# A change to a kernel

A Trainium2 kernel in raw Bass. Each change is traced through the code before it is run; then its result is given, and at the end why.

## The inputs

From the reference program:

~~~python
D_MODEL = 1024
BATCH = 1
SEQ = 256
DEPTH = 1
GRID_W = 64
CTX_LEN = 256
HEAD_DIM = 64
GLA_WIDTH = D_MODEL // 4
RWKV_WIDTH = D_MODEL // 4
SSD_WIDTH = D_MODEL - GLA_WIDTH - RWKV_WIDTH
GLA_HEADS = GLA_WIDTH // HEAD_DIM
GLA_DV = HEAD_DIM
GLA_DK = HEAD_DIM // 2
GLA_KEY_WIDTH = GLA_HEADS * GLA_DK
GLA_GATE_RANK = 16
GLA_GATE_TAU = 16.0
GLA_CHUNK = 16
RWKV_HEADS = RWKV_WIDTH // HEAD_DIM
RWKV_N = HEAD_DIM
RWKV_DECAY_RANK = 32
RWKV_A_RANK = 32
RWKV_GATE_RANK = 64
RWKV_DECAY_SCALE = 0.606531
RWKV_LN_EPS = 64e-5
SSD_HEADS = SSD_WIDTH // HEAD_DIM
SSD_P = HEAD_DIM
SSD_N = 128
SSD_GROUPS = 2
SSD_CONV = 4
SSD_CHUNK = 64
N_EXPERTS = 32
TOP_K = 4
D_FF = D_MODEL
SWIGLU_LIMIT = 7.0
SWIGLU_ALPHA = 1.702
NORM_EPS = 1e-6
GLA_COLS = 2 * GLA_KEY_WIDTH + 2 * GLA_WIDTH + 2 * GLA_GATE_RANK
RWKV_COLS = 3 * RWKV_WIDTH + 2 * RWKV_DECAY_RANK + RWKV_A_RANK + RWKV_GATE_RANK
SSD_XBC = SSD_WIDTH + 2 * SSD_GROUPS * SSD_N
IN_COLS = GLA_COLS + RWKV_COLS + SSD_COLS
~~~

The reference program's inputs, by name, type and shape:

~~~text
x: float32 [1, 256, 1024]
c: float32 [1, 1024]
ctx: float32 [1, 256, 1024]
c_ctx: float32 [1024]
w_ada: float32 [1, 1024, 6144]
b_ada: float32 [1, 6144]
norm1_g: float32 [1, 1024]
norm2_g: float32 [1, 1024]
w_in: float32 [1, 1024, 3280]
gla_gate_w: float32 [1, 2, 16, 128]
gla_gate_b: float32 [1, 2, 128]
gla_norm_g: float32 [1, 4, 64]
rw_mu: float32 [1, 2, 928]
rw_w0: float32 [1, 2, 256]
rw_w2: float32 [1, 2, 32, 256]
rw_a0: float32 [1, 256]
rw_a2: float32 [1, 32, 256]
rw_g2: float32 [1, 64, 256]
rw_kk: float32 [1, 256]
rw_ka: float32 [1, 256]
rw_rk: float32 [1, 4, 64]
rw_lnx_g: float32 [1, 4, 64]
rw_lnx_b: float32 [1, 4, 64]
ssd_conv_w: float32 [1, 4, 1024]
ssd_conv_b: float32 [1, 1024]
ssd_dt_bias: float32 [1, 2, 8]
ssd_a_log: float32 [1, 2, 8]
ssd_d: float32 [1, 8]
ssd_norm_g: float32 [1, 512]
w_out: float32 [1, 1024, 1024]
router_w: float32 [1, 1024, 32]
router_b: float32 [1, 32]
moe_w_gu: float32 [1, 32, 1024, 2048]
moe_b_gu: float32 [1, 32, 2048]
moe_w_down: float32 [1, 32, 1024, 1024]
moe_b_down: float32 [1, 32, 1024]
final_norm_g: float32 [1024]
~~~

## The kernel

This version passes the check below. Parts that the changes do not touch are left out, as marked.

~~~python
from contextlib import ExitStack
import concourse.bass as bass
import numpy as np
from concourse import mybir
from concourse.alu_op_type import AluOpType as ALU
F32 = mybir.dt.float32
I32 = mybir.dt.int32
ACT = mybir.ActivationFunctionType
P = 128
D, L, NT = 1024, 256, 512
KD = D // P
GRID_W = 64
DECAY = 0.606531
E, TOPK, FF, SLOTS = 32, 4, 1024, 64
EXTRA = L * TOPK // SLOTS
WORDS = 53152
LIMIT, ALPHA = 7.0, 1.702
EPS = 1e-6
NC_LEVELS = (64, 32, 16, 8, 4, 2, 1)
GLA0, RW0, SSD0, DT0 = 0, 800, 1728, 3264
(C_ID, C_TI, C_ONE, C_TIB, C_TX, C_TXB, C_BTI, C_BTX, C_BTIB, C_BTXB, C_HEAD) = range(11)
C_LEVEL = 11
C_DIAG2 = C_LEVEL + len(NC_LEVELS)
C_GBLK = C_DIAG2 + 1
C_IOTA = C_GBLK + 2
C_N = C_IOTA + 1
# ... lines 27 to 44 left out
    def __init__(self, table, full, free):
        self.full, self.free, self.at = full, free, {}
        fills, drains = [0] * len(full), [0] * len(full)
        for name, group, parts in table:
            fills[group] += 1
            self.at[name] = (group, fills[group], drains[group], drains[group] + parts)
            drains[group] += parts
        self.fills, self.drains = fills, drains
    def group(self, name):
        return self.at[name][0]
    def claim(self, pe, name):
        g, _, before, _ = self.at[name]
        if before > 0:
            pe.wait_ge(self.free[g], before)
    def filled(self, name, ins):
        ins.then_inc(self.full[self.at[name][0]], 1)
    def arrived(self, eng, name):
        g, value, _, _ = self.at[name]
        eng.wait_ge(self.full[g], value)
    def drained(self, name, ins):
        ins.then_inc(self.free[self.at[name][0]], 1)
    def partly(self, eng, name, parts):
        g, _, before, _ = self.at[name]
        eng.wait_ge(self.free[g], before + parts)
    def emptied(self, eng, name):
        g, _, _, after = self.at[name]
        eng.wait_ge(self.free[g], after)
PROJ = [
# ... lines 73 to 87 left out
W_GROUPS = [(SSD0 + 1024, 512, ("B", "C")), (SSD0 + 512, 512, ("xs0", "xs1")), (SSD0, 512, ("z0", "z1")),
            (0, 512, ("gq", "gv")), (512, 288, ("og", "lg")), (RW0, 512, ("rr", "rk")), (RW0 + 512, 416, ("rv", "low"))]
ADA_AFTER = (1, 1, 1, 1, 2, 1, 1, 0, 2, 1, 2, 1, 1, 1)
BUSY_STATE, BUSY_SOLVE, BUSY_TILE = 6, 4, 4
BWD_ORDER = [3, 2, 1, 0, 7, 6, 5, 4]
# ... lines 93 to 130 left out
def hybrid_block(nc, a):
    with ExitStack() as ctx:
        sem = lambda name: ctx.enter_context(nc.semaphore(name))
        arena = ctx.enter_context(nc.sbuf_tensor("arena", [P, WORDS], F32))
        ints = ctx.enter_context(nc.sbuf_tensor("ints", [P, 2 * EXTRA + 8], I32))
        PS = ctx.enter_context(nc.psum_tensor("PS", [P, 8, 512], F32))
        class Area:
            def __init__(self, start, end):
                self.at, self.end = start, end
            def take(self, *shape):
                n = int(np.prod(shape))
                ap = arena[:, self.at:self.at + n]
                self.at += n
                assert self.at <= self.end, (self.at, self.end, shape)
                if len(shape) == 2:
                    ap = ap.rearrange("p (a b) -> p a b", a=shape[0])
                if len(shape) == 3:
                    ap = ap.rearrange("p (a b c) -> p a b c", a=shape[0], b=shape[1])
                if len(shape) == 4:
                    ap = ap.rearrange("p (a b c d) -> p a b c d", a=shape[0], b=shape[1], c=shape[2])
                return ap
        keep = Area(0, WORDS)
        C = keep.take(C_N, P)
        pc = keep.take(162)
        w0b, gbb = keep.take(512), keep.take(256)
        dtb, alog, rbb = keep.take(16), keep.take(16), keep.take(E)
        W2A, gwb, g2w = keep.take(512), keep.take(256), keep.take(256)
        dtw, rtw = keep.take(KD, 16), keep.take(KD, E)
        csil = keep.take(KD, 32)
        modrow = keep.take(512)
        mod = keep.take(48, 2)
        A1, A2 = keep.take(KD, 2), keep.take(KD)
        small = keep.take(64)
        muc, dall, dcol = keep.take(8), keep.take(8), keep.take(4)
        xT, cat = keep.take(KD, L), keep.take(KD, L)
        slots = [None] * 14
        for s in (2, 3, 4, 5, 0, 1):
            slots[s] = keep.take(2048)
        big0 = keep.at - 4096
        u_area = Area(keep.at, WORDS)
        rT, lowT, sgT = u_area.take(2, L), u_area.take(NT), u_area.take(L)
        kT, vT = u_area.take(2, NT), u_area.take(2, NT)
        after_rwkv_inputs = u_area.at
        KQ, gkc, gvT, gog, lgT = u_area.take(2, L), u_area.take(L), u_area.take(2, NT), u_area.take(2, L), u_area.take(NT)
        sz, xsT, BT, CT = u_area.take(4, L), u_area.take(4, NT), u_area.take(2, NT), u_area.take(2, L)
        scratch0 = u_area.at
        xtok, hT = None, None
        tail = Area(WORDS - 8192, WORDS)
        xtok, hT = tail.take(4, D), tail.take(KD, NT)
        for s in range(2):
            slots[12 + s] = hT.rearrange("p k t -> p (k t)")[:, 2048 * s:2048 * s + 2048]
        sa = Area(scratch0, WORDS - 8192)
        prow = sa.take(2, P)
        diagR = sa.take(4, P)
        sb_ = Area(scratch0, WORDS - 8192 + 4096)
        xtk, Btok = sb_.take(4, 512), sb_.take(2, 256)
        dtk = sb_.take(4, 16)
        adt, wct, cumc = sb_.take(4, 16), sb_.take(2, 16), sb_.take(4, 16)
        dtmp = sb_.take(3, 64)
        ea = sb_.take(16)
        xw = sb_.take(2, 2, 512)
        Sst = sb_.take(2, 512)
        scF, scB = sb_.take(2, 3, P), sb_.take(2, 3, P)
        eD, EI, CI, WD = sb_.take(2, 768), sb_.take(2, 512), sb_.take(2, 512), sb_.take(2, 768)
        ssq = sb_.take(4, L)
        gz = sb_.take(4, 256)
        gzt = ssq
        gp = Area(big0 - 8192, big0 - 4096)
        gE, gkt, gkw = gp.take(2, 256), gp.take(2, P), gp.take(2, 256)
        gvk = gp.take(4, 256)
        gSt = gp.take(2, 256)
        gcum, qI = gp.take(2, L), gp.take(2, L)
        gs_ = Area(scratch0, WORDS - 8192 + 4096)
        lv, lk = gs_.take(2, 512), gs_.take(2, 512)
        att = gs_.take(4, 2, L)
        gO, gsq = gs_.take(2, L), gs_.take(2, L)
        RWKV_WORDS = 22560
        ra = Area(WORDS - RWKV_WORDS, WORDS)
        assert WORDS - RWKV_WORDS >= after_rwkv_inputs
        low = Area(big0, big0 + 4096)
        TT = [low.take(4, 4, P) for _ in range(2)]
        rp = Area(big0 - 4096, big0)
        lw = rp.take(4, 512)
        kk, ba = rp.take(2, NT), rp.take(2, NT)
        ktmp = [TT[0].rearrange("p a b c -> p (a b c)")[:, 1024 * i:1024 * i + 1024].rearrange("p (a b) -> p a b", a=2) for i in range(2)]
        BVs = [ra.take(4, 256) for _ in range(2)]
        mb = [ra.take(2, 4, P) for _ in range(2)]
        mk = [ra.take(4, P) for _ in range(2)]
        bm = [ra.take(4, P) for _ in range(2)]
        XX = [ra.take(4, 2, P) for _ in range(2)]
        bt = [ra.take(4, 512) for _ in range(2)]
        Us = [ra.take(2, 256) for _ in range(2)]
        RH = [ra.take(256) for _ in range(2)]
        assert ra.at >= gs_.at
        al = [ra.take(2, NT) for _ in range(2)]
        rho = [ra.take(2, L) for _ in range(2)]
        be = [ra.take(2, P) for _ in range(2)]
        ka = [ra.take(2, P) for _ in range(2)]
        eb = [ra.take(3, 2, P) for _ in range(2)]
        Vt = ra.take(4, 256)
        ST = [ra.take(2, P) for _ in range(2)]
        wc = [ra.take(2, 8) for _ in range(2)]
        oT, bon, rgt = ra.take(2, L), ra.take(2, L), ra.take(2, L)
        assert ra.at == WORDS
        osq = XX[0].rearrange("p a b c -> p (a b c)")[:, 0:512]
        WM = [eb[d].rearrange("p a b c -> p (a b c)")[:, 0:512].rearrange("p (i c e) -> p i c e", i=2, c=2) for d in range(2)]
        bon_tmp = eb[0].rearrange("p a b c -> p (a b c)")[:, 0:512]
        ma = Area(big0 + 4096, WORDS)
        for s in range(6, 12):
            slots[s] = ma.take(2048)
        h2T = ma.take(KD, L)
        h2k, xk = ma.take(2, D), ma.take(2, D)
        m5r, fgr = ma.take(D), ma.take(D)
        hg, actT = ma.take(KD, SLOTS), ma.take(4, 2, SLOTS)
        glu_at = ma.at
        glu, lin, sgm, act_ = ma.take(512), ma.take(512), ma.take(512), ma.take(512)
        ye = ma.take(512)
        sel, selw = ma.take(2, SLOTS), ma.take(2, 2, SLOTS)
        SW = ma.take(L)
        bgrow = ma.take(2 * FF)
        this_e = ma.take(SLOTS)
        gates, spos = ma.take(2, E), ma.take(2, E)
        lgt = ma.take(2, E)
        rt1, rt2, rt3, rt4 = ma.take(2, E), ma.take(2, E), ma.take(2, E), ma.take(2, E)
        top8 = ma.take(2, 8)
        gT = ma.take(L)
        ibase = ma.take(E + EXTRA)
        cand, onehot = ma.take(4), ma.take(EXTRA)
        r2 = ma.take(L)
        msk3 = ma.take(2, 96)
        sq2 = cat.rearrange("p k t -> p (k t)")
        dg = ma.take(16, P)
        bdn = arena[:, glu_at:glu_at + D]
        full = [sem(f"pair_full{g}") for g in range(4)]
        free = [sem(f"pair_free{g}") for g in range(4)]
        R = Rounds(round_table(), full, free)
        consts_in, rows_in, x_in, mats_in = sem("consts_in"), sem("rows_in"), sem("x_in"), sem("mats_in")
        late_in = sem("late_in")
        zeroed = sem("zeroed")
        slot_full = [sem(f"slot_full{s}") for s in range(14)]
        slot_free = [sem(f"slot_free{s}") for s in range(14)]
        named = lambda names: [sem(n) for n in names.split()]
        vec_step, act_step, moe_vec = named("vec_step act_step moe_vec")
        pool_step, kk_norm = named("pool_step kk_norm")
        silu_c, squares1, var1, std1, diag_ready, mod_ready = named("silu_c squares1 var1 std1 diag_ready mod_ready")
        conv_init, conv_silu = named("conv_init conv_silu")
        dt_abs, dt_exp, dt_ready, ctx_w, xw_ready = named("dt_abs dt_exp dt_ready ctx_w xw_ready")
        E_ready, w_ready, ssq_ready, sn_std = named("E_ready w_ready ssq_ready sn_std")
        gz_abs, gz_exp, g_ready, gkw_ready, qi_exp, qi_ready = named("gz_abs gz_exp g_ready gkw_ready qi_exp qi_ready")
        lv_arg, lv_exp, lk_ready, gsq_ready, gn_std, gla_done = named("lv_arg lv_exp lk_ready gsq_ready gn_std gla_done")
        rw_tanh, rz_sig, lw_ready, kk_sq, kk_std, rw_pre, gate_sig = named(
            "rw_tanh rz_sig lw_ready kk_sq kk_std rw_pre gate_sig")
        rw_in, osq_ready, o_std, cat_ready = named("rw_in osq_ready o_std cat_ready")
        st_ready = [sem(f"st_ready{d}") for d in range(2)]
        wm_ready = [sem(f"wm_ready{d}") for d in range(2)]
        x2_sq, dg_ready, n2_std, h2_scaled, h2_ready = named("x2_sq dg_ready n2_std h2_scaled h2_ready")
        rt_max, rt_exp, mask_ready, gates_ready, onehot_ready = named("rt_max rt_exp mask_ready gates_ready onehot_ready")
        sel_ready, gathered, hg_ready, glu_ready, sig_ready, act_ready = named(
            "sel_ready gathered hg_ready glu_ready sig_ready act_ready")
        ye_ready, selT_done, sw_ready, scattered, y_init = named("ye_ready selT_done sw_ready scattered y_init")
        actT_done, actT_ready, te_ready = named("actT_done actT_ready te_ready")
        y_read, f_sq, f_var, f_std, out_ready, out_done = named("y_read f_sq f_var f_std out_ready out_done")
        N_ROWS, N_MATS = 22, 18
        def pair(name, n=1024):
            g = R.group(name)
            return PS[:, 2 * g:2 * g + 2, :].rearrange("p a b -> p (a b)")[:, 0:n]
        def o_of(h):
            return h % 2 * 2 + h // 2
        def Cb(i, n=1):
            return C[:, i:i + n, :].rearrange("p a b -> p (a b)")
        loads = [(n if n < 6 else n + 6, 1, "ada", n) for n in range(8)]
        def streamed(kind, n):
            return (2 * ((n + 1) % 2), 2, "in", n) if kind == "in" else (4 + n % 2, 1, "ada", n)
        used, n_ada = [], 8
        for i, (name, _) in enumerate(PROJ):
            used += [("in", g) for g, (_, _, names) in enumerate(W_GROUPS) if names[-1] == name]
            used += [("ada", n_ada + j) for j in range(ADA_AFTER[i])]
            n_ada += ADA_AFTER[i]
        loads += [streamed(kind, n) for kind, n in (("in", 0), ("in", 1), ("ada", 8), ("ada", 9))]
        loads += [streamed(kind, n + 2) for kind, n in used if n + 2 < (len(W_GROUPS) if kind == "in" else 24)]
        loads += [(2 + n, 1, "out", n) for n in range(4)]
        base = [0] * 14
        holder = [None] * 14
        place, before = {}, {}
        for s, width, kind, n in loads:
            before[kind, n] = sorted({h for h in holder[s:s + width] if h})
            base[s] += 1
            place[kind, n] = (s, base[s])
            for q in range(s, s + width):
                holder[q] = (s, base[s])
        def w_in_tile(n):
            s = place["in", n][0]
            lo = {0: big0, 2: big0 - 8192}[s]
            w = W_GROUPS[n][1]
            return arena[:, lo:lo + KD * w].rearrange("p (k c) -> p k c", k=KD)
        w_ada_k = a["w_ada"][0].rearrange("(k p) c -> k p c", p=P)
        w_in_k = a["w_in"][0].rearrange("(k p) c -> p k c", p=P)
        w_out_k = a["w_out"][0].rearrange("(k p) c -> p k c", p=P)
        gu_k = a["moe_w_gu"][0].rearrange("e (k p) c -> e k p c", p=P)
        dn_k = a["moe_w_down"][0].rearrange("e (k p) c -> e p k c", p=P)
        block = ctx.enter_context(nc.Block())
        @block.sync
        def _(sp):
            def slot_wait(kind, n):
                for s, count in before[kind, n]:
                    sp.wait_ge(slot_free[s], count)
            sp.dma_start(Cb(C_ID), a["consts"][:, 0:P]).then_inc(consts_in, 16)
            sp.dma_start(xtok[:, 0:2, :], a["ctx"][0].rearrange("(i p) d -> p i d", p=P)).then_inc(x_in, 16)
            sp.dma_start(xtok[:, 2:4, :], a["x"][0].rearrange("(i p) d -> p i d", p=P)).then_inc(x_in, 16)
            def load_ada(n):
                s = place["ada", n][0]
                slot_wait("ada", n)
                sp.dma_start(slots[s], w_ada_k[n % 8, :, n // 8 * 2048:n // 8 * 2048 + 2048]).then_inc(slot_full[s], 16)
            for n in range(8):
                load_ada(n)
            sp.wait_ge(zeroed, 1)
            def mats(dst, src):
                sp.dma_start(dst, src).then_inc(mats_in, 16)
            def spread(dst, src):
                mats(dst, src.partition_broadcast(P))
            for d in range(2):
                spread(w0b[:, 256 * d:256 * d + 256], a["rw_w0"][0, d, :])
                spread(gbb[:, P * d:P * d + P], a["gla_gate_b"][0, d, :])
                spread(dtb[:, 8 * d:8 * d + 8], a["ssd_dt_bias"][0, d, :])
                spread(alog[:, 8 * d:8 * d + 8], a["ssd_a_log"][0, d, :])
                mats(W2A[32 * d:32 * d + 32, 256 * d:256 * d + 256], a["rw_w2"][0, d])
                mats(gwb[16 * d:16 * d + 16, P * d:P * d + P], a["gla_gate_w"][0, d])
            spread(rbb, a["router_b"][0])
            spread(dall, a["ssd_d"][0])
            mats(W2A[64:96, 0:256], a["rw_a2"][0])
            mats(g2w[0:64, :], a["rw_g2"][0])
            mats(dtw[:, :, :], a["w_in"][0].rearrange("(k p) c -> p k c", p=P)[:, :, DT0:DT0 + 16])
            mats(rtw[:, :, :], a["router_w"][0].rearrange("(k p) c -> p k c", p=P))
            for s, _, kind, n in loads[8:]:
                if (kind, n) == ("ada", 8):
                    sp.dma_start(Cb(1, C_N - 1), a["consts"][:, P:]).then_inc(consts_in, 16)
                if kind == "in":
                    c0, w, _ = W_GROUPS[n]
                    slot_wait("in", n)
                    sp.dma_start(w_in_tile(n), w_in_k[:, :, c0:c0 + w]).then_inc(slot_full[s], 16)
                elif kind == "ada":
                    load_ada(n)
            sp.wait_ge(gla_done, 1)
            for n in range(4):
                if n == 2:
                    sp.wait_ge(rw_in, 8)
                s = place["out", n][0]
                slot_wait("out", n)
                sp.dma_start(slots[s].rearrange("p (k c) -> p k c", k=2), w_out_k[:, 2 * n:2 * n + 2, :])\
                    .then_inc(slot_full[s], 16)
            sp.wait_ge(cat_ready, 1)
            sp.dma_start(bgrow[0:E, :], a["moe_b_gu"][0]).then_inc(late_in, 16)
            sp.dma_start(bdn[0:E, 0:D], a["moe_b_down"][0]).then_inc(late_in, 16)
            def load_expert(n, e, first):
                for s in range(12):
                    if not first:
                        sp.wait_ge(slot_free[s], n + (base[s]))
                    if s < 8:
                        src = gu_k[bass.ds(e, 1), s, :, :].rearrange("a p c -> p (a c)")
                        dst = slots[s]
                    else:
                        src = dn_k[bass.ds(e, 1), :, 2 * (s - 8):2 * (s - 8) + 2, :].rearrange("a p k c -> p (a k) c")
                        dst = slots[s].rearrange("p (k c) -> p k c", k=2)
                    if first and 2 <= s <= 5:
                        sp.wait_ge(slot_free[s], base[s])
                    sp.dma_start(dst, src).then_inc(slot_full[s], 16)
            load_expert(0, 0, True)
            with sp.Fori(1, E) as n:
                load_expert(n, n, False)
            R.emptied(sp, "lst")
            extra = sp.value_load(ints[0:1, 0:1], min_val=0, max_val=EXTRA)
            with sp.If(extra > 0):
                with sp.Fori(0, extra) as j:
                    e = sp.value_load(ints[0:1, bass.ds(j + 8, 1)], min_val=0, max_val=E - 1)
                    load_expert(j + E, e, False)
            for i in range(2):
                sp.wait_ge(out_ready, i + 1)
                sp.dma_start(a["out"][0, i * P:(i + 1) * P, :], xk[:, i, :]).then_inc(out_done, 16)
            sp.wait_ge(out_done, 32)
        @block.gpsimd
        def _(pool):
            pool.memset(csil, 0.0)
            pool.memset(prow[:, :, :], 0.0)
            pool.memset(W2A[0:64, :], 0.0)
            pool.memset(gwb[0:32, :], 0.0).then_inc(zeroed, 1)
            B = lambda i: pc[:, 88 + i:89 + i]
            steps = [0]
            def run(ins):
                ins.then_inc(pool_step, 1)
                steps[0] += 1
                pool.wait_ge(pool_step, steps[0])
            for name in ("yp2", "yp3", "gc"):
                R.emptied(pool, name)
            for i, b in enumerate((P,) + NC_LEVELS):
                nb = L // (2 * b)
                F_ = gcum[:, 0, :].rearrange("p (n h w) -> p n h w", n=nb, h=2)
                B_ = gcum[:, 1, :].rearrange("p (n h w) -> p n h w", n=nb, h=2)
                arg = lv[:, i % 2, :].rearrange("p (x n h w) -> p x n h w", x=2, n=nb, h=2)
                mid_f = F_[:, :, 0, b - 1:b].to_broadcast([P, nb, b])
                mid_b = B_[:, :, 1, 0:1].to_broadcast([P, nb, b])
                if i >= 2:
                    pool.wait_ge(lk_ready, i - 1)
                run(pool.tensor_tensor(arg[:, 0, :, 0, :], mid_f, F_[:, :, 0, :], ALU.subtract))
                run(pool.tensor_tensor(arg[:, 0, :, 1, :], mid_b, B_[:, :, 1, :], ALU.subtract))
                run(pool.tensor_tensor(arg[:, 1, :, 0, :], B_[:, :, 0, :], mid_b, ALU.subtract))
                pool.tensor_tensor(arg[:, 1, :, 1, :], F_[:, :, 1, :], mid_f, ALU.subtract).then_inc(lv_arg, 1)
                if i == 2:
                    pool.wait_ge(kk_norm, 1)
                    run(pool.tensor_tensor(kk, kk, ktmp[1], ALU.mult))
                if i == 3:
                    R.emptied(pool, "ra")
                    for c in range(2):
                        run(pool.tensor_scalar(ktmp[0][:, c, :], ba[:, c, :], -1.0, B(20 + c), ALU.add, ALU.mult))
                if i == 4:
                    run(pool.tensor_scalar(ktmp[0], ktmp[0], 1.0, None, ALU.add))
                if i == 5:
                    run(pool.tensor_tensor(kT, kT, ktmp[0], ALU.mult))
                if i == 6:
                    run(pool.tensor_tensor(ba, ba, kk, ALU.mult))
            for c in range(2):
                run(pool.tensor_scalar(bon[:, c, :], rT[:, c, :], B(22 + c), None, ALU.mult))
            pool.tensor_tensor(bon, bon, kT[:, :, L:NT], ALU.mult).then_inc(rw_pre, 1)
            pool.wait_ge(gla_done, 1)
            for d in range(2):
                last = pool.memset(ST[d], 0.0)
            last.then_inc(zeroed, 1)
            pool.wait_ge(cat_ready, 1)
            pool.memset(ye, 0.0).then_inc(ye_ready, 1)
            pool.memset(SW, 0.0).then_inc(sw_ready, 1)
            pool.memset(hg[:, 0, :], 0.0).then_inc(hg_ready, 1)
            pool.memset(act_, 0.0).then_inc(act_ready, 1)
            pool.memset(ibase, 0.0).then_inc(zeroed, 1)
        @block.scalar
        def _(act):
            steps = [0]
            def step(ins):
                ins.then_inc(act_step, 1)
                steps[0] += 1
            def settle():
                act.wait_ge(act_step, steps[0])
            act.wait_ge(zeroed, 1)
            ra_, rb_ = prow[:, 0, :], prow[:, 1, :]
            def rows(dst, src):
                act.dma_start(dst, src).then_inc(rows_in, 16)
            rows(ra_[0:48, :], a["b_ada"][0].rearrange("(r p) -> r p", p=P))
            rows(ra_[48:56, :], a["c"][0].rearrange("(r p) -> r p", p=P))
            rows(ra_[56:64, :], a["c_ctx"].rearrange("(r p) -> r p", p=P))
            rows(ra_[64:72, :], a["norm1_g"][0].rearrange("(r p) -> r p", p=P))
            rows(ra_[72:80, :], a["norm2_g"][0].rearrange("(r p) -> r p", p=P))
            rows(ra_[80:88, :], a["final_norm_g"].rearrange("(r p) -> r p", p=P))
            for i in range(2):
                mu = a["rw_mu"][0, i, :]
                rows(rb_[8 * i:8 * i + 6, :], mu[0:768].rearrange("(r p) -> r p", p=P))
                rows(rb_[8 * i + 6:8 * i + 7, 0:96], mu[768:864].rearrange("(r p) -> r p", r=1))
                rows(rb_[8 * i + 7:8 * i + 8, 0:64], mu[864:928].rearrange("(r p) -> r p", r=1))
            rows(rb_[16:18, :], a["rw_a0"][0].rearrange("(r p) -> r p", p=P))
            rows(rb_[18:20, :], a["rw_kk"][0].rearrange("(r p) -> r p", p=P))
            rows(rb_[20:22, :], a["rw_ka"][0].rearrange("(r p) -> r p", p=P))
            rows(rb_[22:24, :], a["rw_rk"][0].rearrange("(r b) n -> r (b n)", b=2))
            rows(rb_[24:26, :], a["rw_lnx_g"][0].rearrange("(r b) n -> r (b n)", b=2))
            rows(rb_[26:28, :], a["rw_lnx_b"][0].rearrange("(r b) n -> r (b n)", b=2))
            rows(rb_[28:60, :], a["ssd_conv_w"][0].rearrange("j (t p) -> (j t) p", p=P))
            rows(rb_[60:68, :], a["ssd_conv_b"][0].rearrange("(r p) -> r p", p=P))
            rows(rb_[68:72, :], a["ssd_norm_g"][0].rearrange("(r p) -> r p", p=P))
            rows(rb_[72:74, :], a["gla_norm_g"][0].rearrange("(r b) n -> r (b n)", b=2))
            act.wait_ge(x_in, 32)
            for i in range(4):
                act.activation((cat, xsT)[i // 2].rearrange("p k t -> p (k t)")[:, 1024 * (i % 2):1024 * (i % 2) + 1024], xtok[:, i, :], ACT.Square,
                               accum_out=small[:, i:i + 1]).then_inc(squares1, 1)
            for i in range(2):
                R.arrived(act, f"x{i}")
                R.drained(f"x{i}", act.copy(xT[:, 4 * i:4 * i + 4, :].rearrange("p a b -> p (a b)"), pair(f"x{i}")))
            act.wait_ge(var1, 1)
            act.activation(small[:, 8:12], small[:, 4:8], ACT.Sqrt).then_inc(std1, 1)
            R.emptied(act, "prm")
            act.activation(csil[:, :, 0:2].rearrange("p k s -> p s k"), pc[:, 48:64].rearrange("p (s k) -> p s k", s=2), ACT.Silu)\
               .then_inc(silu_c, 1)
            act.wait_ge(mod_ready, 1)
            act.wait_ge(squares1, 4)
            for i in range(4):
                R.arrived(act, f"h{i}")
                k = 2 * i
                step(act.activation(hT[:, k, 0:L], pair(f"h{i}")[:, 0:L], ACT.Identity,
                                    bias=mod[:, k, 1:2], scale=A1[:, k, 1:2]))
                ins = act.activation(hT[:, k, L:NT], pair(f"h{i}")[:, L:NT], ACT.Identity,
                                     bias=mod[:, k, 0:1], scale=A1[:, k, 0:1])
                R.drained(f"h{i}", ins)
            conv = {"B": (BT, 4, NT), "C": (CT, 6, L), "xs0": (xsT[:, 0:2, :], 0, NT), "xs1": (xsT[:, 2:4, :], 2, NT)}
            def conv_start(name):
                dst, tile, n = conv[name]
                R.arrived(act, name)
                for j in range(2):
                    act.activation(dst[:, j, :], pair(name)[:, 512 * j:512 * j + n], ACT.Identity,
                                   bias=pc[:, 88 + 60 + tile + j:88 + 61 + tile + j],
                                   scale=pc[:, 88 + 28 + 16 + tile + j:88 + 29 + 16 + tile + j]).then_inc(conv_init, 1)
            def conv_end(name):
                dst, _, n = conv[name]
                R.emptied(act, name)
                act.activation(dst, dst, ACT.Silu).then_inc(conv_silu, 1)
            conv_start("B")
            conv_start("C")
            conv_end("B")
            conv_start("xs0")
            conv_end("C")
            conv_start("xs1")
            conv_end("xs0")
            conv_end("xs1")
            act.wait_ge(dt_abs, 1)
            step(act.activation(dtmp[:, 1, :], dtmp[:, 0, :], ACT.Exp))
            act.wait_ge(mats_in, 16 * N_MATS)
            act.activation(ea, alog, ACT.Exp).then_inc(dt_exp, 1)
            settle()
            act.activation(dtmp[:, 2, :], dtmp[:, 1, :], ACT.Ln, bias=1.0).then_inc(dt_exp, 1)
            for q in range(2):
                R.arrived(act, f"z{q}")
# ... lines 546 to 638 left out
            def chunk_decays(i):
                for d in range(2):
                    ch = i if d == 0 else BWD_ORDER[i]
                    if i >= 2:
                        act.wait_ge(st_ready[d], i - 1)
                    for c in range(2):
                        ins = act.activation(WM[d][:, i % 2, c, :], Cb(C_HEAD), ACT.Copy, scale=wc[d][:, c, ch:ch + 1])
                        if c == 0:
                            step(ins)
                    ins.then_inc(wm_ready[d], 1)
# ... lines 649 to 682 left out
            def expert(n):
                act.wait_ge(gathered, n + 1)
                act.copy(hg.rearrange("p k t -> p (k t)"), PS[:, 2, :]).then_inc(hg_ready, 1)
                act.wait_ge(glu_ready, n + 1)
                act.activation(sgm, glu, ACT.Sigmoid, scale=ALPHA).then_inc(sig_ready, 1)
                act.wait_ge(selT_done, n + 1)
                act.copy(SW, PS[:, 3, 0:L]).then_inc(sw_ready, 1)
                act.wait_ge(actT_done, n + 1)
                act.copy(actT.rearrange("p a b c -> p (a b c)"), PS[:, 2, :]).then_inc(actT_ready, 1)
                act.wait_ge(slot_free[11], n + base[11] + 1)
                act.copy(ye, PS[:, 3, :]).then_inc(ye_ready, 1)
# ... lines 694 to 721 left out
        def _(dve):
            steps = [0]
            def step(ins):
                ins.then_inc(vec_step, 1)
                steps[0] += 1
            def settle():
                dve.wait_ge(vec_step, steps[0])
            def run(ins):
                step(ins)
                settle()
# ... lines 732 to 734 left out
            B = lambda i, n=1: pc[:, 88 + i:88 + i + n]
# ... lines 736 to 745 left out
            def modulation(i):
                R.arrived(dve, f"ada{i}")
                if i:
                    R.arrived(dve, f"mt{i - 1}")
                R.drained(f"ada{i}", dve.tensor_copy(modrow, pair(f"ada{i}", 512)))
                R.arrived(dve, f"mt{i}")
                R.drained(f"mt{i}", dve.tensor_tensor(
                    mod[:, 16 * i:16 * i + 16, :].rearrange("p (j c) s -> p j c s", j=4),
                    pair(f"mt{i}", 512).rearrange("p (c j r) -> p j c r", c=4, j=4)[:, :, :, 0:2],
                    pc[:, 16 * i:16 * i + 16].rearrange("p (j c) -> p j c", j=4).unsqueeze(3).to_broadcast([P, 4, 4, 2]), ALU.add))
                R.emptied(dve, f"mt{i}")
# ... lines 757 to 776 left out
            def rows_of(ap, n):
                parts = [] if n == L else [ap[:, 0:L].rearrange("p (r w) -> p r w", r=1)]
                return parts + [ap[:, n - L:n].rearrange("p (r w) -> p r w", w=GRID_W)]
# ... lines 780 to 865 left out
            def exponents(h):
                e, dc = eD[:, h % 2, :], pair(f"dc{h}", 512)
                R.partly(dve, f"dc{h}", 1)
                for i, (lo, hi, src, col) in enumerate(((0, 256, dc[:, 0:256], cumc[:, 2, h:h + 1]),
                                                        (256, 384, dc[:, 128:256], cumc[:, 3, h:h + 1]),
                                                        (384, 512, dc[:, 256:384], cumc[:, 2, 8 + h:9 + h]),
                                                        (512, 768, dc[:, 256:512], cumc[:, 3, 8 + h:9 + h]))):
                    ins = dve.tensor_scalar(e[:, lo:hi], src, col, 0.0, ALU.subtract, ALU.min)
                    if i < 3:
                        step(ins)
                R.drained(f"dc{h}", ins)
# ... lines 877 to 895 left out
            def gather_heads(q):
                R.arrived(dve, f"yp{q}")
                R.drained(f"yp{q}", dve.scalar_tensor_tensor(out=cat[:, 4 + q, :], in0=xsT[:, q, L:NT], scalar=dcol[:, q:q + 1],
                                                            in1=pair(f"yp{q}", L), op0=ALU.mult, op1=ALU.add))
# ... lines 900 to 996 left out
            for tt in range(4):
# ... lines 998 to 1000 left out
                for d in range(2):
# ... lines 1002 to 1006 left out
                    EP, EM, EX = eb[d][:, 0], eb[d][:, 1], eb[d][:, 2]
# ... lines 1008 to 1188 left out
                def mark(i, ins, other=None):
                    ins.then_inc(other or moe_vec, 1)
                    if other:
                        dve.wait_ge(other, n + 1)
                    else:
                        dve.wait_ge(moe_vec, n * k + i)
# ... lines 1195 to 1228 left out
        def _(pe):
            owed = []
            def mm(out, lhsT, rhs, start=True, stop=True, skip=False):
                ins = pe.matmul(out, lhsT, rhs, start=start, stop=stop, skip_group_check=skip)
                return ins
            def pay(ins):
                if owed:
                    ins.then_inc(owed.pop(0), 1)
                return ins
            def stay_busy(name, n):
                for _ in range(n):
                    pe.matmul(pair(name)[:, 0:P], Cb(C_ID), Cb(C_ONE), start=True, stop=True)
# ... lines 1241 to 1243 left out
            for i in range(2):
# ... lines 1245 to 1249 left out
                R.filled(f"x{i}", ins)
            pe.wait_ge(rows_in, 16 * N_ROWS)
            pe.transpose(pair("prm")[:, 0:88], prow[0:88, 0, :], ident[0:88, 0:88])
            R.filled("prm", pe.transpose(pair("prm")[:, 128:202], prow[0:74, 1, :], ident[0:74, 0:74]))
# ... lines 1254 to 1270 left out
            def modulation_columns(i):
                R.emptied(pe, f"ada{i}")
                R.claim(pe, f"mt{i}")
                for c in range(4):
                    ins = pe.transpose(pair(f"mt{i}")[:, c * P:c * P + P], modrow[:, c * P:c * P + P], ident)
                    if c < 3:
                        pay(ins)
                R.filled(f"mt{i}", ins)
# ... lines 1279 to 1392 left out
            def gla_state():
                pe.wait_ge(gkw_ready, 1)
                R.emptied(pe, "gvt")
                R.claim(pe, "gS")
                for d in range(2):
                    for t in range(2):
                        ins = mm(pair("gS")[:, 256 * d:256 * d + 256], gkw[:, t, P * d:P * d + P], gvk[:, t, :], start=t == 0, stop=t == 1)
                R.filled("gS", ins)
            def running_sums(h):
                name = f"dc{h}"
                R.claim(pe, name)
                out = pair(name)
                for d, (u1, u2, m1, m2, lo) in enumerate(((2, 3, C_TI, C_TI, P), (3, 2, C_ONE, C_TIB, 0))):
                    col = 8 * d + h
                    mm(out[:, 256 * d:256 * d + 256], adt[:, u1, col:col + 1].to_broadcast([P, P]), Cb(m1, 2), stop=False)
                    ins = mm(out[:, 256 * d + lo:256 * d + lo + P], adt[:, u2, col:col + 1].to_broadcast([P, P]), Cb(m2), start=False)
                R.filled(name, ins)
# ... lines 1410 to 1516 left out
                def by_heads(name, pairs_):
                    R.claim(pe, name)
                    for x, (st, mv) in enumerate(pairs_):
                        for h in range(4):
                            half, c, o = slice(64 * (h % 2), 64 * (h % 2) + 64), h // 2, o_of(h)
                            ins = mm(pair(name)[:, 256 * o + P * x:256 * o + P * x + P], st[half, c, :], mv[half, c, :])
                    R.filled(name, ins)
# ... lines 1524 to 1570 left out
                def by_pair(ap, c):
                    return ap.rearrange("p (b s e) -> p b s e", b=2, s=2)[:, :, c, :]
# ... lines 1573 to 1628 left out
            def project(i, tiles_k):
                for k in tiles_k:
                    s, nth = place["out", k // 2]
                    if i == 0 and k % 2 == 0:
                        pe.wait_ge(slot_full[s], 16 * nth)
                    w = slots[s].rearrange("p (k c) -> p k c", k=2)[:, k % 2, :]
                    for j in range(4):
                        m = 4 * i + j
                        ins = mm(pair(f"w{i}")[:, L * j:L * j + L], w[:, m * P:m * P + P], cat[:, k, :],
                                 start=k == 4 and j % 2 == 0, stop=k == 3, skip=True)
                return ins
# ... lines 1640 to 1668 left out
            def by_token(nm, src):
                for t in range(2):
                    R.claim(pe, f"{nm}{t}")
                    for k in range(KD):
                        ins = pe.transpose(pair(f"{nm}{t}")[:, k * P:k * P + P], src[:, k, t * P:t * P + P], ident)
                    R.filled(f"{nm}{t}", ins)
# ... lines 1675 to 1716 left out
            def scatter(ts, last=False):
                for t in ts:
                    for half in range(2):
                        rows = slice(64 * half, 64 * half + 64)
                        ins = mm(PS[:, 4 + 2 * t + half, :], SW[rows, t * P:t * P + P], ye[rows, :], start=False, stop=last, skip=True)
                return ins
# ... lines 1723 to 1775 left out
_INS = ["x", "c", "ctx", "c_ctx", "w_ada", "b_ada", "norm1_g", "norm2_g", "w_in", "gla_gate_w", "gla_gate_b", "gla_norm_g",
# ... lines 1777 to 1779 left out
def kernel(**inputs):
# ... lines 1781 to 1786 left out
    for name, value in sent.items():
        arrays[f"in_{name}"] = value
        aps[name] = nc.dram_tensor(f"in_{name}", value.shape, mybir.dt.from_np(value.dtype), kind="ExternalInput").ap()
    aps["out"] = nc.dram_tensor("out_0", (1, L, D), F32, kind="ExternalOutput").ap()
# ... lines 1791 to 1793 left out
~~~

## The check

Each version is built for the chip and then run in the instruction-level simulator with its race detector on. The run must end, and the outputs must be finite and agree with the reference within bounds. A version can fail by a data race, a semaphore race, a deadlock, NaN or inf, wrong values, a read of memory that it has not written, or a refusal by the build. The simulator fills memory that was never written with NaN and refuses most reads of bytes that still belong to an earlier tile.

## Change 1, to the kernel above

~~~diff
--- before.py
+++ after.py
@@ -342,6 +342,8 @@
                 slot_wait("ada", n)
                 sp.dma_start(slots[s], w_ada_k[n % 8, :, n // 8 * 2048:n // 8 * 2048 + 2048]).then_inc(slot_full[s], 16)
             for n in range(8):
+                if n == 0:
+                    sp.wait_ge(rows_in, 16 * 22)
                 load_ada(n)
             sp.wait_ge(zeroed, 1)
             def mats(dst, src):
~~~

### Trace

1. The diff has one hunk, in the sync queue's program. Inside `for n in range(8):`, before `load_ada(n)`, it adds `if n == 0: sp.wait_ge(rows_in, 16 * 22)`. It touches the semaphore `rows_in`, with a threshold of 352. No buffer, bank, shape or index changes.

2. What increments `rows_in`? The scalar queue's `rows(dst, src)` does `act.dma_start(dst, src).then_inc(rows_in, 16)`. Counting calls: six into `ra_` (b_ada, c, c_ctx, norm1_g, norm2_g, final_norm_g). The loop `for i in range(2)` makes three each, so 6, total 12. Then a0, kk, ka, rk, lnx_g, lnx_b, conv_w, conv_b, norm_g and gla_norm_g make 10, total 22. The total is 22 * 16 = 352, equal to the new threshold and to `N_ROWS` in `N_ROWS, N_MATS = 22, 18`. The count is reachable exactly, and `pe.wait_ge(rows_in, 16 * N_ROWS)` already uses it.

3. Can the 22 DMAs be issued without sync's later work? The scalar queue starts with `act.wait_ge(zeroed, 1)`, then the 22 `rows` calls, with no wait among them. `zeroed` reaches 1 from `pool.memset(gwb[0:32, :], 0.0).then_inc(zeroed, 1)`, the fourth gpsimd instruction, with no wait before it. So the chain is gpsimd memsets, then `zeroed`, then the scalar DMAs, then `rows_in` = 352, then sync. No link needs a sync instruction after the new wait. Question: does any link need one before it? No: the sources are DRAM inputs, and `prow` is cleared by gpsimd.

4. Does any later consumer deadlock from the delay? Sync has already issued the `C_ID` load and both `x_in` loads before the loop, so `act.wait_ge(x_in, 32)` and the PE transposes of x can proceed. The eight ada loads come after. They use `loads[0..7]`, placed on slots n for n < 6 and n + 6 for 6 and 7, that is 0 to 5, 12 and 13. Their `slot_wait` lists are those holding earlier `holder` entries; for n < 8 all holders are None except none repeated, so the lists are empty. Those of 12 and 13 alias `hT`; their first reuse of `hT` is by `h0`, gated on `mod_ready`, which follows the ada products. The delay only moves these loads later, so their consumers wait longer on `slot_full`.

5. Does the extra wait create a cycle through PE? PE waits on `x_in` or consts for the x transposes, then on `rows_in`, then does `prm`. `prm` needs no ada load from what is printed, and the lines of the ada matmuls that follow wait on `slot_full`. Those are produced after the sync wait, which does not depend on PE. The cycle closes nowhere.

6. Could sync's wait be a semaphore race, met by different increments? The threshold 352 equals the sum of all increments printed on `rows_in`; every DMA must land in full. The Trainium skill says an intermediate count does not tell which bytes landed when DMAs share a semaphore, and that the full count does; 352 is the full count, so only completion of all 22 meets it. Nothing decrements or clears it in the printed lines.

7. Does the shift reorder any data access that relied on sync being early? Data written by the ada loads goes to `slots` regions. Do these overlap regions written early by others? Slots 12 and 13 lie in `hT`; slots 0 to 5 lie in `keep`. Early writers: scalar squares of x write `cat` and the first 2048 words of `xsT`, at addresses in `u_area`; `prow` is at `scratch0`; `small`, `csil`. `cat` precedes the slots in `keep`, and `xsT` and `prow` follow `keep.at`, below the tail `WORDS - 8192`, where `sa` is bounded. `hT` follows `xtok` in the tail, 4096 words each. No overlap. `gcum` and `gp` share `big0 - 8192`, the region of slots 2 and 3, yet gpsimd writes there only after `R.emptied(pool, "yp2")` and later rounds, far after the ada rounds are consumed; `TT` and `rp` likewise come later.

8. The later `sp.wait_ge(zeroed, 1)` is now already met, since `rows_in` depends on it. The mats loads still come after the memsets. The threshold's literal is an int, and a wait on sync is the same form as `sp.wait_ge(zeroed, 1)`.

9. Weighing: the riskiest point is the sync queue blocking before all weight loads. It is closed by `act.wait_ge(zeroed, 1)`, whose only needed increment comes from gpsimd with no prior wait, and by 22 calls giving 352. The cost is start-up time only. The forecast is a pass.

Verdict before the run: it passes the check (chance of passing: 96 in 100).

### Result

The version passed the check.

## Why change 1 passed

A near version failed with a semaphore race:

~~~text
SemaphoreRace: SP (I-58) waits for semaphore $109 rows_in >= 192, which can be met by Activation (I-477) (incremented it to 16), Activation (I-478) (incremented it to 32), Activation (I-479) (incremented it to 48), Activation (I-480) (incremented it to 64), Activation (I-481) (incremented it to 80), Activation (I-482) (incremented it to 96), Activation (I-483) (incremented it to 112), Activation (I-484) (incremented it to 128), Activation (I-485) (incremented it to 144), Activation (I-486) (incremented it to 160), Activation (I-487) (incremented it to 176), Activation (I-488) (incremented it to 192) and also by Activation (I-487) (incremented it to 176), Activation (I-488) (incremented it to [cut]
~~~

From that version to this one:

~~~diff
--- before.py
+++ after.py
@@ -343,6 +343,6 @@
                 sp.dma_start(slots[s], w_ada_k[n % 8, :, n // 8 * 2048:n // 8 * 2048 + 2048]).then_inc(slot_full[s], 16)
             for n in range(8):
-                if n == 2:
-                    sp.wait_ge(rows_in, 16 * 12)
+                if n == 0:
+                    sp.wait_ge(rows_in, 16 * 22)
                 load_ada(n)
             sp.wait_ge(zeroed, 1)
~~~

The version holds because the threshold in `sp.wait_ge(rows_in, 16 * 22)` is the full total of `rows_in`. The scalar queue calls `rows` 22 times, each ending in `.then_inc(rows_in, 16)`, so the semaphore ends at 352 and can reach that value only when every one of those DMAs has fully landed. The wait is also reachable: the scalar queue issues them after `act.wait_ge(zeroed, 1)`, and the gpsimd memset that raises `zeroed` follows no wait.

The near version waited `if n == 2` for `16 * 12`, that is 192 of 352. The message reports that `rows_in >= 192` can be met by the increments of I-477 to I-488 and also by a set that begins at I-487; the rest is cut. With 22 DMAs in flight on one semaphore, any sufficient mix of increments reaches 192, so the wait does not identify the first 12 loads.

The rule comes from the message, and the DMA page agrees: a shared count can be filled by a later DMA's early engine completions, and an intermediate value does not tell which bytes landed. The differing lines change both the threshold and the place of the wait; it is the threshold that removes the ambiguity. No simulator run settles the chip's behaviour.

The trace in hindsight. The forecast was right. Step 6 decided it: 352 is the full count, so only all 22 DMAs meet it; steps 2 and 3 give the count and reachability, and 6 + 6 + 10 = 22 recounts correctly.

Step 7's "the first 2048 words of `xsT`" is true, and it is the whole buffer: `xsT` is `take(4, NT)`, 2048 words in all. Step 7 is false in saying of the `gp` region that "gpsimd writes there": in the printed lines gpsimd only reads `gcum` there and writes the differences to `lv`, which lies at `scratch0`. The no-overlap finding stands.

Step 5's "needs no ada load from what is printed" and step 4's "gated on `mod_ready`, which follows the ada products" lean partly on left-out lines; the pass settles the deadlock doubt for this build.

To carry over. When a wait is added on a semaphore that several in-flight DMAs share, check that its threshold equals the full sum of their increments, or that each increment it does not count is ordered after the wait or after the increments it counts, and that none of the DMAs it counts depends on an instruction of the waiting queue after the wait.
